# A change to a kernel

A Trainium2 kernel in Tile. Each change is traced through the code before it is run; then its result is given, and at the end why.

## The inputs

From the reference program:

~~~python
D_MODEL = 2048
BATCH = 1
SEQ = 256
DEPTH = 2
HEAD_DIM = 128
MIX_WIDTH = 2048
Q_BLOCK = 128
ROPE_THETA = 10000.0
EPS = 1e-6
MASKED = -1e30
FORCED = 1e9
NSA_HEADS = 8
NSA_KV_GROUPS = 2
NSA_CMP_LEN = 32
NSA_CMP_STRIDE = 16
NSA_CMP_HIDDEN = 256
NSA_SEL_LEN = 64
NSA_SEL_TOPN = 16
NSA_WINDOW = 512
DIFF_HEADS = 4
DIFF_QK_DIM = 64
DIFF_V_DIM = 128
DSA_HEADS = 12
DSA_KV_HEADS = 4
IDX_HEADS = 16
IDX_DIM = 64
DSA_TOPK_MAX = 256
MEM_HEADS = 4
MEM_LEN = 256
EVEN_SPLITS = (
    NSA_HEADS * HEAD_DIM,
    6 * NSA_KV_GROUPS * HEAD_DIM,
    NSA_HEADS * 3,
    NSA_HEADS * HEAD_DIM,
    DIFF_HEADS * 2 * DIFF_QK_DIM,
    DIFF_HEADS * 2 * DIFF_QK_DIM,
    DIFF_HEADS * DIFF_V_DIM,
    DIFF_HEADS * DIFF_V_DIM,
    MEM_HEADS * HEAD_DIM,
    MEM_HEADS * HEAD_DIM,
)
EVEN_IN = sum(EVEN_SPLITS)
ODD_IN = sum(ODD_SPLITS)
DEPTH_2 = 1
POOL_WIDTH = 1024
POOL_WINDOWS = (2, 4, 8, 16)
POOL_GROUPS = len(POOL_WINDOWS)
POOL_GROUP = POOL_WIDTH // POOL_GROUPS
def setup_inputs(seed=0):
    out = dict(first_inputs(seed))
    for name, value in second_inputs(seed + 1).items():
        if name != "x":
            out[name + "_2"] = value
    return out
def setup_inputs(seed=0):
    import zlib
    import numpy as np
    out = dict(_drawn_inputs(seed))
    spreads = {}
    factors = {'norm_gain': 3.049,
     'mem_norm_gain': 8.0,
     'mem_qk_gain': 8.0,
     'nsa_qk_gain': 8.0,
     'diff_qk_gain': 5.539,
     'diff_lambda': 7.103,
     'diff_subln_gain': 6.381,
     'dsa_qk_gain': 8.0,
     'g_mix_2': 4.806,
     'g_cross_2': 8.0,
     'g_mem_2': 8.0,
     'g_ffn_2': 64.0,
     'g_final_2': 7.839}
    for name, (base, spread) in spreads.items():
        noise = np.random.default_rng([zlib.crc32(name.encode()), seed]).standard_normal(out[name].shape)
        drawn = base * np.exp(spread * noise) if base else spread * noise
        out[name] = __import__('jax').numpy.asarray(drawn.astype(out[name].dtype))
    for name, factor in factors.items():
        out[name] = (out[name] * factor).astype(out[name].dtype)
    return out
~~~

## The kernel

This version passes the check below. Parts that the changes do not touch are left out, as marked.

~~~python
from collections import deque
from contextlib import ExitStack
import numpy as np
import concourse.bass as bass
import concourse.tile as tile
from concourse import mybir
from concourse._compat import with_exitstack
F32 = mybir.dt.float32
F32R = mybir.dt.float32r
BF = mybir.dt.bfloat16
I32 = mybir.dt.int32
U32 = mybir.dt.uint32
AF = mybir.ActivationFunctionType
OP = mybir.AluOpType
AX = mybir.AxisListType
# ... lines 16 to 18 left out
D = 2048
# ... lines 20 to 22 left out
NG, NGM0, MG, GMIX, GCROSS, GMEM, GFFN = 0, 1, 2, 3, 4, 5, 6
# ... lines 24 to 35 left out
def _constants():
    c = np.zeros((128, C_TOT), np.float32)
    def put(name, a):
        o, w = C_OFF[name]
        a = np.asarray(a, np.float32)
        a = a.reshape(a.shape[0], -1)
        c[:a.shape[0], o:o + w] = a
    put("ident", np.eye(128))
    for dim, nm in ((128, "128"), (64, "64")):
# ... lines 45 to 48 left out
        cs = np.concatenate([np.cos(ang), np.cos(ang)], 1).reshape(2, 128, dim).transpose(1, 0, 2)
        sn = np.concatenate([-np.sin(ang), np.sin(ang)], 1).reshape(2, 128, dim).transpose(1, 0, 2)
# ... lines 51 to 59 left out
    put("cmpmask", np.where(ok, 0.0, NEG).reshape(2, 128, 15).transpose(1, 0, 2))
# ... lines 61 to 66 left out
    put("fold", fold.reshape(128, 30))
# ... lines 68 to 70 left out
    put("dmul", n.reshape(2, 128, 256).transpose(1, 0, 2))
# ... lines 72 to 80 left out
    put("pool", pool.reshape(2, 128, 4, 256).transpose(1, 2, 0, 3))
    return c
class Piece:
    def __init__(self, gen):
        self.gen, self.wait, self.turn = gen, (), 0
        self.done, self.value = False, None
    def ready(self):
        return all(p.done for p in self.wait)
class Flow:
    WINDOW = 4
    def __init__(self):
        self.side = deque()
        self.turn = 0
        self.rate = 2
    def add(self, gen):
        p = Piece(gen)
        self.side.append(p)
        return p
    def pump(self, n=None):
        ready = []
        for p in self.side:
            if p.ready():
                ready.append(p)
# ... lines 104 to 106 left out
        for p in ready[:self.rate if n is None else n]:
# ... lines 108 to 115 left out
    def need(self, *pieces):
        while not all(p.done for p in pieces):
            assert self.pump(), "side work waits for work that is not there"
        return pieces[0].value if len(pieces) == 1 else [p.value for p in pieces]
    def finish(self):
        while self.side:
            assert self.pump(), "side work waits for work that is not there"
@with_exitstack
def stack_kernel(ctx: ExitStack, tc: tile.TileContext, io, upto=99, dbg=None):
    nc = tc.nc
# ... lines 126 to 132 stand in the diff
    ident = cp.tile([128, 128], F32, name="ident")
    nc.sync.dma_start(ident, io["consts"][:, :128])
    cst = lc.tile([128, C_OFF["dmul"][0] - 128], F32, name="cst")
    nc.sync.dma_start(cst, io["consts"][:, 128:C_OFF["dmul"][0]])
    def con(name, p=128):
        o, w = C_OFF[name]
        return cst[:p, o - 128:o - 128 + w]
    identb = lc.tile([128, 128], BF, name="identb")
    nc.vector.tensor_copy(identb, ident)
    causb = lc.tile([128, 128], BF, name="causb")
    nc.vector.tensor_copy(causb, con("causal"))
    gp = cp.tile([128, 7, KT], F32, name="gp")
    nc.sync.dma_start(gp, io["gains_p"])
    ones = lc.tile([128, 1], F32, name="ones")
    nc.gpsimd.memset(ones, 1.0)
    half_neg = cp.tile([128, 8], F32, name="half_neg")
    nc.gpsimd.memset(half_neg, -0.5)
    mg = lc.tile([128, 4], F32, name="mg")
    nc.sync.dma_start(mg, io["mem_gain_p"])
    mgain = lc.tile([128, 2], F32, name="mgain")
    for i in range(2):
        nc.vector.tensor_tensor(mgain[:, i:i + 1], mg[:, 2 * i:2 * i + 1], mg[:, 2 * i + 1:2 * i + 2],
# ... lines 155 to 178 stand in the diff
        nc.gpsimd.tensor_scalar(u[:p, :n], ss, inv_n, EPS, op0=OP.mult, op1=OP.add)
        nc.gpsimd.tensor_tensor(out, u[:p, :n], half_neg[:p, :n], op=OP.pow)
    def split_T(t, src, gain):
        if gain is None:
            nc.scalar.activation(t[:, 0, :], src, AF.Copy)
            nc.vector.tensor_tensor(t[:, 1, :], src, t[:, 0, :].bitcast(F32), op=OP.subtract)
        else:
            nc.scalar.activation(t[:, 0, :], src, AF.Copy, scale=gain)
            nc.vector.scalar_tensor_tensor(t[:, 1, :], src, gain, t[:, 0, :].bitcast(F32),
                                           op0=OP.mult, op1=OP.subtract)
    def row_scale(A, tot, bank):
        A.rstd = sp.tile([128, 2], F32, name="rstd", bufs=3)
        power_rstd(A.rstd, tot, 1.0 / D)
        pt = bank()
        for tb in range(2):
            nc.tensor.transpose(pt[:, tb * 128:(tb + 1) * 128],
                                A.rstd[:, tb:tb + 1].to_broadcast([128, 128]), ident)
# ... lines 196 to 208 stand in the diff
    def chunk_in(A, row, bank):
        c = len(A.T) // 4
        for kk in range(2):
            pt = bank(4)
            for j in range(2):
                for tb in range(2):
                    w = (2 * kk + j) * 128
                    nc.tensor.transpose(pt[:, 2 * j + tb, :], row[tb][:, w:w + 128], ident)
# ... lines 217 to 219 left out
        for tb in range(2):
            junk = sp.tile([128, 512], BF, name="junk", bufs=1)
            nc.scalar.activation(junk, row[tb], AF.Square, accum_out=A.ss[:, tb, c:c + 1])
        if c == 3:
            tot = sp.tile([128, 2], F32, name="xtot", bufs=2)
            nc.vector.tensor_reduce(tot, A.ss, axis=AX.X, op=OP.add)
            row_scale(A, tot, bank)
    def proj_N(blks, T, psum, order=None):
        P = [psum.tile([128, 512], F32, name="pp") for _ in range(2)]
        order = order or range(len(blks))
        for i, b in enumerate(order):
            hi, lo = split_block(blks[b])
            for part in range(2):
                for j in range(2):
                    h = T[2 * b + j]
                    w = slice(j * 512, (j + 1) * 512)
                    for tb in range(2):
                        t = slice(tb * 128, (tb + 1) * 128)
                        if part == 0:
                            mm(P[tb], h[:, 0, t], hi[:, w], i == 0 and j == 0, False)
                            mm(P[tb], h[:, 1, t], hi[:, w], False, False)
                        else:
                            mm(P[tb], h[:, 0, t], lo[:, w], False, i == len(blks) - 1 and j == 1)
            fl.pump()
        return P
    def proj_T(blks, T, psum, order=None):
        P = [psum.tile([128, 512], F32, name="pp").rearrange("p (j t) -> p j t", j=2) for _ in range(2)]
        order = order or range(len(blks))
        for i, b in enumerate(order):
            hi, lo = split_block(blks[b])
            for part in range(2):
                for j in range(2):
                    h = T[2 * b + j]
                    for c in range(4):
                        w = slice(j * 512 + c * 128, j * 512 + (c + 1) * 128)
                        o = P[c // 2][:, c % 2, :]
                        if part == 0:
                            mm(o, hi[:, w], h[:, 0, :], i == 0 and j == 0 and c % 2 == 0, False)
                            mm(o, hi[:, w], h[:, 1, :], False, False)
                        else:
                            mm(o, lo[:, w], h[:, 0, :], False, i == len(blks) - 1 and j == 1 and c % 2 == 1)
            fl.pump()
        return P
    def proj_small(src, n, hT, bank):
        hi, lo = [], []
# ... lines 265 to 267 left out
        while k < KT:
            m = min(per, KT - k)
            hi, lo = split_block(src[:, k * n:(k + m) * n])
            for j in range(m):
                w = slice(j * n, (j + 1) * n)
                mm(P, hi[:, w], hT[k][:, 0, :], k == 0, False)
                mm(P, hi[:, w], hT[k][:, 1, :], False, False)
                mm(P, lo[:, w], hT[k][:, 0, :], False, k == KT - 1)
                k += 1
        return P
    def blocks(name, c):
# ... lines 279 to 285 stand in the diff
        def bank(n=None):
            t = sd.tile([128, 512], F32, name="sd")
            return t if n is None else t.rearrange("p (a b) -> p a b", a=n)
        main = {"raw", "dv", "zr", "th", "xc", "xT", "vs", "vw", "kTs", "kTw", "rows", "rawT"}
        def t2(name):
            if name in main:
                return ap.tile([128, 512], F32, name=name, tag="t2m", bufs=12)
            return ap.tile([128, 512], F32, name=name, tag="t2s", bufs=12)
        def t4(name):
            return ap.tile([128, 1024], F32, name=name, tag="t4", bufs=8)
        def t2p(name):
            return t2(name).rearrange("p (j t) -> p j t", j=2)
        def evac_N(P, rstd, name="raw"):
            out = []
            for tb in range(2):
                r = t2(name)
                nc.scalar.activation(r, P[tb], AF.Copy, scale=rstd[:, tb:tb + 1])
                out.append(r)
            return out
        def head_rms(raw, nh, dim):
            ss = lc.tile([128, 8], F32, name="hss", bufs=4)
            for h in range(nh):
                junk = sp.tile([128, 512], BF, name="junk", bufs=1)
                nc.scalar.activation(junk[:, :dim], raw[:, h, :], AF.Square, accum_out=ss[:, h:h + 1])
            r = lc.tile([128, 8], F32, name="hr", bufs=4)
            power_rstd(r[:, :nh], ss[:, :nh], 1.0 / dim)
            return r
        def rope(out, raw, cg, sg, nh, dim):
            p = raw.shape[0]
# ... lines 315 to 317 left out
            nc.gpsimd.tensor_tensor(t1, raw, cg[:, None, :].to_broadcast([p, nh, dim]), op=OP.mult)
            nc.vector.tensor_tensor(ta[:, :, :half], raw[:, :, half:],
                                    sg[:, None, :half].to_broadcast([p, nh, half]), op=OP.mult)
            nc.vector.tensor_tensor(ta[:, :, half:], raw[:, :, :half],
                                    sg[:, None, half:].to_broadcast([p, nh, half]), op=OP.mult)
            nc.gpsimd.tensor_tensor(out, t1, ta, op=OP.add)
        def gain_tables(cg, sg, cos, sin, gain, nt, dim):
            p = cos.shape[0]
            half = dim // 2
            g = gain[:p, None, :].to_broadcast([p, nt, dim])
# ... lines 328 to 330 left out
        def transpose4(dst, src, nt, scale=None):
            pt = bank(4)
            for h in range(nt):
                nc.tensor.transpose(pt[:, h, :], src[:, h * 128:(h + 1) * 128], ident)
            if scale is None:
                nc.scalar.activation(dst, pt[:, :nt, :], AF.Copy)
            else:
                nc.scalar.activation(dst, pt[:, :nt, :], AF.Copy, scale=scale)
        def softmax_rows(S, n, W, sc, mult=None):
            m = lc.tile([128, 2], F32, name="smm", bufs=4)
            nc.vector.tensor_reduce(m[:, :n], S[:, :n, :W], axis=AX.X, op=OP.max)
# ... lines 342 to 348 left out
            for j in range(n):
                s = sc if isinstance(sc, float) else sc[:, j:j + 1]
                if mult is None:
                    nc.scalar.activation(p[:, j, :W], S[:, j, :W], AF.Exp, bias=nb[:, j:j + 1], scale=s,
                                         accum_out=l[:, j:j + 1])
                else:
                    nc.scalar.activation(p[:, j, :W], S[:, j, :W], AF.Exp, bias=nb[:, j:j + 1], scale=s)
                    nc.vector.scalar_tensor_tensor(p[:, j, :W], p[:, j, :W], 1.0, mult, op0=OP.mult,
                                                   op1=OP.mult, accum_out=l[:, j:j + 1])
# ... lines 358 to 363 left out
        def prob_T(pT, p, n, nsb, tb):
            pt = bank(4)
            for j in range(n):
                for sb in range(nsb):
                    nc.tensor.transpose(pt[:, j * nsb + sb, :], p[:, j, sb * 128:(sb + 1) * 128], ident)
            nc.scalar.activation(pT[:, :n, :nsb, tb * 128:(tb + 1) * 128],
                                 pt[:, :n * nsb, :].rearrange("p (j s) t -> p j s t", j=n), AF.Copy)
        def g_attn_head(qs, ks, sc, masks, causal, mult=None):
            pT = t4("pT").rearrange("p (j s t) -> p j s t", j=2, s=2)
            for tb in range(2):
                W = 128 * (tb + 1) if causal else 256
                t = slice(tb * 128, (tb + 1) * 128)
# ... lines 376 to 398 left out
        def z_in(P, bc):
            out = []
            for c in range(2):
                z = t2p("zr")
                nc.vector.tensor_tensor(z, P[c], bc[:, None, :].to_broadcast([128, 2, 256]), op=OP.mult)
                th = t2p("th")
                nc.scalar.activation(th, z, AF.Tanh, scale=0.5)
                nc.vector.scalar_tensor_tensor(th, th, 1.0, z, op0=OP.add, op1=OP.mult)
                out.append(th)
            return out
        class Mixed:
            def __init__(self, *order):
# ... lines 411 to 417 stand in the diff
                return self.T[k]
            def add(self, ks, gen):
                p = fl.add(gen)
                for k in ks:
                    self.piece[k] = p
            def gate(self, k, th, o):
                def gen():
                    yield [o]
# ... lines 426 to 429 left out
        def out_proj(name, Y, src, dst, nxt):
            for c in range(4):
                row = []
                for tb in range(2):
                    t = t2("xc")
                    nc.sync.dma_start(t, src[:, tb, c * 512:(c + 1) * 512])
                    row.append(t)
                P = proj_N(blocks(name, c), Y, pp, Y.order)
# ... lines 438 to 440 left out
                if nxt is not None:
                    chunk_in(nxt, row, bank)
        def g_prep(raw, dst, nh, dim, cg=None, sg=None, q_scale=None, rows_scale=False, scale=None, nt=4, rot=None):
            for tb in range(2):
# ... lines 445 to 448 left out
                src = raw[tb]
                if rot:
                    rot(src, tb)
                if cg is not None or rows_scale:
                    src = t2("qro")
                    o3 = src[:, :nh * dim].rearrange("p (h d) -> p h d", h=nh)
                    if cg is not None:
                        rope(o3, r3, cg[:, tb, :], sg[:, tb, :], nh, dim)
                        r3 = o3
                    if rows_scale:
                        nc.gpsimd.tensor_tensor(o3, r3, r[:, :nh, None].to_broadcast([128, nh, dim]), op=OP.mult)
                yield
                yield
                transpose4(dst[:, :, tb * 128:(tb + 1) * 128], src, nt, scale=scale)
                yield
        def heads4(name):
            return t4(name).rearrange("p (h t) -> p h t", h=4)
        def mem_kv(layer, A):
            raw = evac_N(proj_N(blocks("w_mem", 2 * layer), A.T, pp), A.rstd)
            kT = heads4("mkT")
            pk = fl.add(g_prep(raw, kT, 4, 128, rows_scale=True, scale=mgain[:, layer:layer + 1]))
            P = proj_N(blocks("w_mem", 2 * layer + 1), A.T, pp)
            v = t4("mv").rearrange("p (s c) -> p s c", s=2)
            for tb in range(2):
                nc.scalar.activation(v[:, tb, :], P[tb], AF.Copy, scale=A.rstd[:, tb:tb + 1])
            return kT, v, pk
        def mem_q(blks, A, mem):
            raw = evac_N(proj_N(blks, A.T, pp), A.rstd)
# ... lines 477 to 481 left out
            kT, v, pk = mem
            def pair(hh):
                hs = (2 * hh, 2 * hh + 1)
                yield [pq, pk]
                pT = yield from g_attn_head([qT[:, h, :] for h in hs], [kT[:, h, :] for h in hs],
                                            lambda tb: qs[:, tb, hs[0]:hs[0] + 2], None, False)
                return (yield from g_attn_out(
                    pT, [(lambda sb, h=h: v[:, sb, h * 128:(h + 1) * 128]) for h in hs], False))
            return [fl.add(pair(hh)) for hh in range(2)]
        def load_T(src):
            xs = []
            for b in range(4):
                for u in range(2):
                    t = t2("xT")
                    nc.sync.dma_start(t, src[b, :, u * 512:(u + 1) * 512])
                    xs.append(t)
            return xs
        def from_T(A, xs):
            acc = None
            for t in xs:
# ... lines 502 to 504 left out
            for t in xs:
                sq = t2("sq")
                nc.gpsimd.tensor_tensor(sq, t, t, op=OP.mult)
                if acc is None:
# ... lines 509 to 516 left out
            tot = sp.tile([128, 2], F32, name="xtot", bufs=2)
            nc.vector.tensor_copy(tot, ps[:, :2])
            row_scale(A, tot, bank)
        def layer0(la, xdst, nxt):
            M, X = Acts(MG), Acts(NG)
# ... lines 522 to 535 left out
            rstd, rbc = X.rstd, X.bc
# ... lines 537 to 558 left out
            for i in range(2):
                junk = sp.tile([128, 512], BF, name="junk", bufs=1)
# ... lines 561 to 585 left out
            def compress(kv):
# ... lines 587 to 616 left out
                ss = lc.tile([128, 8], F32, name="hss", bufs=4)
                for g in range(2):
                    junk = sp.tile([128, 512], BF, name="junk", bufs=1)
# ... lines 620 to 831 left out
        def layer1(la, X, mem1, xsrc, xdst, nxt):
            rstd, rbc = X.rstd, X.bc
# ... lines 834 to 840 left out
            for o in (0, 128):
# ... lines 842 to 844 left out
                tabs.append((cg, sg))
            def W_(c):
                return blocks("w_odd", c)
            iqT, iP = [], []
            def index_q(c):
                raw = evac_N(proj_N(W_(c), X.T, pp), rstd)
                iqT.append(heads4("iqT"))
                iP.append(fl.add(g_prep(raw, iqT[c], 8, 64, c64, s64)))
# ... lines 853 to 855 left out
            def g_index_k(Pg):
                nc.vector.tensor_copy(ikT, Pg)
                yield
                for tb in range(2):
                    t = slice(tb * 128, (tb + 1) * 128)
                    pt = bank(4)
                    nc.tensor.transpose(pt[:, 0, :80], ikT[:, t], ident[:80, :80])
                    ik = la.tile([128, 80], F32, name="ik", bufs=2)
                    nc.scalar.activation(ik, pt[:, 0, :80], AF.Copy, scale=rstd[:, tb:tb + 1])
# ... lines 865 to 871 left out
                    nc.tensor.transpose(pt[:, 0, :], ro.rearrange("p a d -> p (a d)"), ident)
# ... lines 873 to 875 left out
            iP.append(fl.add(g_index_k(proj_small(io["w_ik"], 80, X.T, bank))))
            index_q(1)
            selb = la.tile([128, 2, 256], BF, name="selb")
            def g_index(tb):
                yield iP
                t = slice(tb * 128, (tb + 1) * 128)
                W = 128 * (tb + 1)
                acc = la.tile([128, 256], F32, name="acc", bufs=2)
                for hh in range(8):
                    Ss = []
                    for j in range(2):
                        S = bank(2)
                        pr = slice(64 * j, 64 * j + 64)
                        mm(S[:, 0, :W], iqT[hh // 4][pr, hh % 4, t], kiT[pr, :W], True, True)
                        Ss.append(S)
# ... lines 891 to 909 left out
            raw = evac_N(proj_N(W_(2), X.T, pp), rstd)
            sP = [fl.add(g_index(tb)) for tb in (1, 0)]
            kP = fl.add(g_prep(raw, kT, 4, 128, *tabs[1], rows_scale=True))
            v = evac_N(proj_N(W_(3), X.T, pp), rstd, "dv")
            qsc = la.tile([128, 2, 12], F32, name="nqs")
            qT, qP = [None] * 3, [None] * 3
            def dsa_q(c):
                raw = evac_N(proj_N(W_(4 + c), X.T, pp), rstd)
# ... lines 918 to 931 left out
            mos = mem_q(W_(10), X, mem1)
            os = []
            for c in range(3):
                dsa_q(c)
                os += [fl.add(g_dsa(2 * c + u)) for u in range(2)]
            zm = z_in(proj_T(W_(11), X.T, pp), rbc)
            for c in range(2):
                Y.gate(12 + 2 * c, zm[c], mos[c])
            for c in range(3):
                z = z_in(proj_T(W_(7 + c), X.T, pp), rbc)
# ... lines 942 to 955 stand in the diff
            nc.sync.dma_start(posi, io["pos"])
            posf = lc.tile([128, 2], F32, name="posf", bufs=1)
            nc.vector.tensor_copy(posf, posi)
            ang = lc.tile([128, 2, 16], F32, name="ang", bufs=1)
            for tb in range(2):
                nc.vector.tensor_scalar(ang[:, tb, :], con("inv"), posf[:, tb:tb + 1], None, op0=OP.mult)
            cs = ap2.tile([128, 2, 2, 16], F32, name="cs")
            for f, shift in ((0, 0.25), (1, 0.0)):
# ... lines 964 to 967 left out
                src = ang
                for cc in _two_pi():
                    nc.vector.scalar_tensor_tensor(rr, kk, -cc, src, op0=OP.mult, op1=OP.add)
                    src = rr
# ... lines 972 to 977 left out
            nc.sync.dma_start(dmul, io["consts"][:, o:o + 512].rearrange("p (t s) -> p t s", t=2))
            dmask = ap2.tile([128, 2, 256], BF, name="dmask")
            nc.vector.tensor_scalar(dmask, dmul, 0.0, NEG, op0=OP.is_equal, op1=OP.mult)
            psc = ap2.tile([128, 8], F32, name="psc")
            nc.sync.dma_start(psc, io["pool_scale"])
            Y = Mixed(4, 5, 6, 7, 0, 1, 2, 3)
            def part_rope(raw, tb):
# ... lines 985 to 987 left out
                cb = cs[:, tb, 0, None, :].to_broadcast([128, 4, 16])
                sb = cs[:, tb, 1, None, :].to_broadcast([128, 4, 16])
# ... lines 990 to 997 left out
            def W_(c):
                return blocks("w_in2", c)
            kT, qT, v = [None] * 2, [None] * 2, [None] * 2
            kP, qP = [None] * 2, [None] * 2
            def dil_k(c):
                raw = evac_N(proj_N(W_(4 + c), X.T, pp), rstd)
                kT[c] = heads4("dkT")
                kP[c] = fl.add(g_prep(raw, kT[c], 4, 128, rot=part_rope))
            def dil_q(c):
                raw = evac_N(proj_N(W_(2 + c), X.T, pp), rstd)
                qT[c] = heads4("nqT")
                qP[c] = fl.add(g_prep(raw, qT[c], 4, 128, rot=part_rope))
            def dil_v(c):
                v[c] = evac_N(proj_N(W_(6 + c), X.T, pp), rstd, "dv")
# ... lines 1012 to 1022 left out
            def pool_in(c):
                pv = evac_N(proj_N(W_(c), X.T, pp), rstd, "dv")
                return pv, raw_block(io["w_pool"][c])
            def g_pool(g, pv, wpl):
                bm = t2p("bm")
                o = C_OFF["pool"][0] + g * 512
                nc.sync.dma_start(bm, io["consts"][:, o:o + 512].rearrange("p (s t) -> p s t", s=2))
# ... lines 1030 to 1032 left out
                for ct in range(2):
                    w = slice(gg * 256 + ct * 128, gg * 256 + (ct + 1) * 128)
# ... lines 1035 to 1037 left out
                nc.scalar.activation(mx, ps, AF.Copy)
                yield
                py = bank(2)
                for et in range(2):
                    for ct in range(2):
                        q = (2 * gg + ct) * 256 + et * 128
                        mm(py[:, et, :], wpl[:, q:q + 128], mx[:, ct, :], et == 0 and ct == 0, et == 1 and ct == 1)
                yield
                for et in range(2):
                    Y.put(2 * g + et, py[:, et, :], psc[:, 2 * g + et:2 * g + et + 1])
# ... lines 1048 to 1051 left out
                for i in (2 * c, 2 * c + 1):
                    Y.add([8 + 2 * i, 9 + 2 * i], g_dil(i))
            for c in range(2):
                p = pool_in(c)
                for g in (2 * c, 2 * c + 1):
                    Y.add([2 * g, 2 * g + 1], g_pool(g, *p))
            out_proj("w_out2", Y, xsrc, xdst, X2)
            if upto == 2:
                return
# ... lines 1061 to 1067 stand in the diff
            for c in range(2):
                nc.vector.tensor_tensor(ckT[:, 2 * c:2 * c + 2, :], P[c],
                                        M2.bc[:, None, :].to_broadcast([128, 2, 256]), op=OP.mult)
            P = proj_T(blocks("w_cross", 2), X2.T, pp)
            for c in range(2):
                nc.vector.tensor_tensor(cqT[:, 2 * c:2 * c + 2, :], P[c],
                                        X2.bc[:, None, :].to_broadcast([128, 2, 256]), op=OP.mult)
            Y = Mixed(0, 1)
            def g_cross(hh):
# ... lines 1077 to 1088 left out
            P = proj_N(blocks("w_cross", 1), M2.T, pp)
            for tb in range(2):
                nc.scalar.activation(cv[:, tb, :], P[tb], AF.Copy, scale=M2.rstd[:, tb:tb + 1])
            cvP.done = True
            out_proj("w_co", Y, xdst, xsrc, nxt)
        def dump(src):
            for c in range(4):
                for tb in range(2):
                    t = t2("xc")
# ... lines 1098 to 1104 stand in the diff
            return dump(xd0)
        with tc.tile_pool(name="ap1", bufs=1) as ap1:
            layer1(ap1, X1, mem1, xd0, xd1, XM if upto > 1 else None)
        if upto == 1:
            return dump(xd1)
        with tc.tile_pool(name="ap2", bufs=1) as ap2:
            mixer(ap2, XM, xd1, xd0, XC if upto > 2 else None, XP if upto > 3 else None)
# ... lines 1112 to 1121 stand in the diff
        scr = C[:, 64:, :].rearrange("p a b -> p (a b)")
        pos = [0]
        def carve(n):
            pos[0] += n
            assert pos[0] <= 64 * 256
            return scr[:, pos[0] - n:pos[0]]
        iota = pk.tile([128, 128], F32, name="iota")
        o = C_OFF["iota128"][0]
        nc.sync.dma_start(iota, io["consts"][:, o:o + 128])
        sk = carve(256).rearrange("p (a k) -> p a k", a=2)
        nc.sync.dma_start(sk, io["sub_keys"])
        eT = pk.tile([128, 3, 256], F32, name="eT")
        with ExitStack() as pu_stack:
            pu = pu_stack.enter_context(tc.tile_pool(name="pu", bufs=4, space=PSUM))
            pg = pu_stack.enter_context(tc.tile_pool(name="pg", bufs=2, space=PSUM))
            pq = pu_stack.enter_context(tc.tile_pool(name="pq", bufs=2, space=PSUM))
            qT = []
            for c in range(4):
                P = proj_T(blocks("w_pq", c), hT, pu)
                for u in range(2):
                    q = carve(512).rearrange("p (j t) -> p j t", j=2)
                    nc.vector.tensor_tensor(q, P[u], rbc[:, None, :].to_broadcast([128, 2, 256]), op=OP.mult)
# ... lines 1144 to 1156 left out
            def top16(v, i, src, tmp):
                iu = i.bitcast(U32)
                nc.vector.max(out=v[:, 0:8], in_=src)
                nc.vector.max_index(out=iu[:, 0:8], in_max=v[:, 0:8], in_values=src)
                nc.vector.match_replace(out=tmp, in_to_replace=v[:, 0:8], in_values=src, imm_value=-3e38)
# ... lines 1162 to 1165 left out
            def topk_steps():
                n = 0
                for tb in range(2):
                    t = slice(tb * 128, (tb + 1) * 128)
                    for hg in range(2):
                        st = []
                        for a in range(2):
# ... lines 1173 to 1176 left out
                            nc.scalar.activation(s, ps, AF.Copy)
                            st.append(s)
                        n += 1
                        for h in range(4):
# ... lines 1181 to 1184 left out
                            nc.gpsimd.tensor_tensor(
                                cd.rearrange("p (i j) -> p i j", i=16),
                                v12[tb][0][:, hh, :, None].to_broadcast([128, 16, 16]),
                                v12[tb][1][:, hh, None, :].to_broadcast([128, 16, 16]), op=OP.add)
                            yield from top16(scv[tb][:, hh, :], sci[tb][:, hh, :], cd, cd2)
                    e1, e2, gate = e12[tb]
                    nc.vector.tensor_scalar(e1.bitcast(U32), sci[tb].bitcast(U32), 4, None, op0=OP.logical_shift_right)
                    nc.vector.tensor_scalar(e2.bitcast(U32), sci[tb].bitcast(U32), 15, None, op0=OP.bitwise_and)
# ... lines 1193 to 1196 left out
                    io16 = iota[:, None, None, :16].to_broadcast([128, 4, 16, 16])
                    for a in range(2):
                        for hg in range(2):
                            hs = slice(4 * hg, 4 * hg + 4)
                            w = oh[hg]
                            nc.vector.tensor_tensor(w, c12[tb][a][:, hs, :, None].to_broadcast([128, 4, 16, 16]), io16,
                                                    op=OP.is_equal)
                            nc.gpsimd.tensor_tensor(w, w, f12[tb][a][:, hs, None, :].to_broadcast([128, 4, 16, 16]),
                                                    op=OP.mult)
                            yield
                            nc.vector.tensor_reduce(e12[tb][a][:, hs, :], w, axis=AX.X, op=OP.add)
                            yield
                    nc.vector.tensor_tensor(gate, scv[tb], scv[tb][:, :, 0:1].to_broadcast([128, 8, 16]), op=OP.subtract)
                    nc.scalar.activation(gate, gate, AF.Exp)
                    den = gt[tb]
                    nc.vector.tensor_reduce(den[:, :8], gate, axis=AX.X, op=OP.add)
                    nc.vector.reciprocal(den[:, 8:], den[:, :8])
                    nc.vector.tensor_tensor(gate, gate, den[:, 8:, None].to_broadcast([128, 8, 16]), op=OP.mult)
                    pt = pq.tile([128, 4, 128], F32, name="pq")
                    for a in range(3):
                        nc.tensor.transpose(pt[:, a, :], e12[tb][a].rearrange("p h k -> p (h k)"), ident)
                    nc.vector.tensor_copy(eT[:, :, t], pt[:, :3, :])
                    yield
            def u_block(e2, nt, pool_lo):
                P = pu.tile([128, 512], F32, name="pp")[:, :256]
                for b in range(2):
                    hi, lo = split_block(io["w_u"][e2, b], nc.gpsimd if pool_lo and b else None)
                    for j in range(8):
                        k = 8 * b + j
                        w = slice(j * 128, (j + 1) * 128)
                        mm(P, hi[:, w], hT[k][:, 0, :], k == 0, False)
                        mm(P, hi[:, w], hT[k][:, 1, :], False, False)
                    for j in range(8):
                        k = 8 * b + j
                        mm(P, lo[:, j * 128:(j + 1) * 128], hT[k][:, 0, :], False, k == KT - 1)
                a = pk.tile([128, 256], F32, name="ua", bufs=2)
                nc.vector.tensor_tensor(a, P, rbc, op=OP.mult)
                if nt < 256:
                    nc.scalar.activation(C[:, e2, nt:], a[:, nt:], AF.Gelu_apprx_tanh)
                if nt:
                    nc.scalar.activation(a[:, :nt], a[:, :nt], AF.Gelu_apprx_tanh)
                    nc.gpsimd.tensor_tensor(C[:, e2, :nt], C[:, e2, :nt], a[:, :nt], op=OP.mult)
# ... lines 1239 to 1250 left out
            def g_quad(q4, n):
                ps = pg.tile([128, 4, 128], F32, name="pg")
                for u in range(4):
                    t = 4 * q4 + u
                    oh1 = pk.tile([128, 128], F32, name="oh1", bufs=3)
                    nc.gpsimd.tensor_scalar(oh1, iota, eT[:, 0, t:t + 1], None, op0=OP.is_equal)
                    oh2 = pk.tile([128, 128], F32, name="oh2", bufs=3)
                    nc.vector.tensor_scalar(oh2, iota, eT[:, 1, t:t + 1], eT[:, 2, t:t + 1], op0=OP.is_equal, op1=OP.mult)
                    mm(ps[:, u, :], oh1, oh2, u == 0, u == 3)
                t4_ = slice(4 * q4, 4 * q4 + 4)
                pe_ = ps.rearrange("p t e -> p e t")
                nc.vector.tensor_tensor(C[:, :n, t4_], C[:, :n, t4_], pe_[:, :n, :], op=OP.mult)
                if n < 128:
                    nc.scalar.activation(C[:, n:, t4_], pe_[:, n:, :], AF.Copy)
            q4 = 0
            for e2 in range(n0, 128):
                u_block(e2, 4 * q4, False)
                while q4 < 64 and q4 * (126 - n0) < 64 * (e2 + 1 - n0):
                    g_quad(q4, e2 + 1)
                    q4 += 1
# ... lines 1271 to 1282 stand in the diff
                        o = py[tb][2 * b + j]
                        w = slice(j * 512, (j + 1) * 512)
                        mm(o, c2[:, 0, t], hi[:, w], e2 == 0, False)
                        mm(o, c2[:, 1, t], hi[:, w], False, False)
# ... lines 1287 to 1319 stand in the diff
        m, e = np.frexp(rest)
        c = float(np.ldexp(np.floor(np.ldexp(m, 9)), int(e) - 9))
        out.append(c)
        rest -= c
    out.append(float(np.float32(rest)))
    return out
def _blocks(w, cols):
    w = np.asarray(w)
    nk = w.shape[0] // 256
    return np.stack([w[:, c:c + 512].reshape(nk, 2, 128, 512).transpose(0, 2, 1, 3).reshape(nk, 128, 1024)
                     for c in cols])
def _prep(inp):
    a = {}
    def rows(v):
        return np.ascontiguousarray(v.reshape(2, 128, D).transpose(1, 0, 2))
    def pk(v):
        return v.reshape(KT, 128).T
    def colsT(v):
        return v.T.reshape(4, 4, 128, 256).transpose(0, 2, 1, 3).reshape(4, 128, 1024)
    a["x"] = rows(inp["x"][0])
    a["xT"] = colsT(inp["x"][0])
    a["memT"] = colsT(inp["mem"][0])
    a["mem2T"] = colsT(inp["mem_2"][0])
    a["consts"] = _constants()
    a["gains_p"] = np.stack([pk(inp["norm_gain"][0]), pk(inp["norm_gain"][1]), pk(inp["mem_norm_gain"]),
                             pk(inp["g_mix_2"][0]), pk(inp["g_cross_2"][0]), pk(inp["g_mem_2"][0]),
                             pk(inp["g_ffn_2"][0])], 1)
    a["mem_gain_p"] = np.ascontiguousarray(inp["mem_qk_gain"].reshape(4, 128).T)
    a["rows"] = np.concatenate([inp["nsa_qk_gain"][0].ravel(), inp["diff_qk_gain"][0].ravel(),
                                inp["diff_subln_gain"][0].ravel(), inp["diff_lambda"][0].ravel(),
                                inp["dsa_qk_gain"][0].ravel()])[None]
    wm = inp["mem_w_kv"]
    a["w_mem"] = np.concatenate([_blocks(wm[0], (0, 512)), _blocks(wm[1], (0, 512))])
    a["w_cross"] = np.concatenate([_blocks(inp["w_ck_2"][0], (0,)), _blocks(inp["w_cv_2"][0], (0,)),
                                   _blocks(inp["w_cq_2"][0], (0,))])
    we = inp["even_w_in"][0]
    a["w_even"] = _blocks(we, (1536, 2048, 1024, 0, 512, 5656, 3608, 4120, 4632, 2584, 3096, 5144, 6168))
    a["w_ag"] = np.ascontiguousarray(we[:, 2560:2584].reshape(KT, 128, 24).transpose(1, 0, 2)).reshape(128, KT * 24)
    a["w_out0"] = _blocks(inp["w_out"][0], (0, 512, 1024, 1536))
    a["cmp_w1"] = np.ascontiguousarray(
        inp["nsa_cmp_w1"][0].reshape(2, 8, 4, 128, 256).transpose(0, 1, 3, 2, 4)).reshape(2, 8, 128, 1024)
    a["cmp_w2"] = np.ascontiguousarray(inp["nsa_cmp_w2"][0].reshape(2, 2, 128, 128).transpose(2, 0, 1, 3))
    a["cmp_pe"] = np.ascontiguousarray(inp["nsa_cmp_pos"][0].transpose(2, 0, 1))
    wo = inp["odd_w_in"][0]
    a["w_odd"] = _blocks(wo, (2560, 3072, 1536, 2048, 0, 512, 1024, 3664, 4176, 4688, 5200, 5712))
    a["w_ik"] = np.ascontiguousarray(wo[:, 3584:3664].reshape(KT, 128, 80).transpose(1, 0, 2)).reshape(128, KT * 80)
    a["w_out1"] = _blocks(inp["w_out"][1], (0, 512, 1024, 1536))
    a["w_in2"] = _blocks(inp["w_in_2"][0], range(0, 4096, 512))
    a["w_pool"] = np.ascontiguousarray(
        inp["w_pool_2"][0].reshape(2, 2, 2, 128, 256).transpose(0, 3, 1, 2, 4)).reshape(2, 128, 1024)
    a["pool_scale"] = np.ascontiguousarray(inp["pool_scale_2"][0].reshape(8, 128).T)
    a["pos"] = np.ascontiguousarray(inp["positions_2"][0].reshape(2, 128).T)
    a["w_out2"] = _blocks(inp["w_out_2"][0], (0, 512, 1024, 1536))
    a["w_co"] = _blocks(inp["w_co_2"][0], (0, 512, 1024, 1536))
    a["w_pq"] = _blocks(inp["w_pq_2"][0], (0, 512, 1024, 1536))
# ... lines 1375 to 1381 stand in the diff
    import concourse.bacc as bacc
    nc = bacc.Bacc("TRN2", target_bir_lowering=False, num_devices=1)
    io = {k: nc.dram_tensor(k, v.shape, mybir.dt.from_np(v.dtype), kind="ExternalInput").ap()
          for k, v in arrays.items()}
    for nm in ("xd0", "xd1"):
        io[nm] = nc.dram_tensor(nm, (128, 2, D), F32, kind="Internal").ap()
    io["out"] = nc.dram_tensor("out_0_dram", (128, 2, D), F32, kind="ExternalOutput").ap()
    with tile.TileContext(nc, schedule_with_timeline_sim=True) as tc:
        stack_kernel(tc, io, upto)
    return nc
def kernel(**inputs):
# ... lines 1393 to 1396 left out
    return r.results[0]["out_0_dram"].transpose(1, 0, 2).reshape(1, 256, D)
~~~

## The check

Each version is built for the chip and then run in the instruction-level simulator with its race detector on. The run must end, and the outputs must be finite and agree with the reference within bounds. A version can fail by a data race, a semaphore race, a deadlock, NaN or inf, wrong values, a read of memory that it has not written, or a refusal by the build. The simulator fills memory that was never written with NaN and refuses most reads of bytes that still belong to an earlier tile. Tile gives a tile its slot at its first write; tiles of one tag take their slots in the order in which the code first writes them, while other ready work may be reordered; a deadlock over slots is found when the kernel is built.

## Change 1, to the kernel above

~~~diff
--- before.py
+++ after.py
@@ -126,7 +126,7 @@
     fl = Flow()
     cp = ctx.enter_context(tc.tile_pool(name="cp", bufs=1))
     sp = ctx.enter_context(tc.tile_pool(name="sp", bufs=4))
-    hp = ctx.enter_context(tc.tile_pool(name="hp", bufs=16))
+    hp = ctx.enter_context(tc.tile_pool(name="hp", bufs=8))
     lay = ctx.enter_context(ExitStack())
     W = {"pool": lay.enter_context(tc.tile_pool(name="wp", bufs=1)), "raw": 4, "hi": 2, "lo": 2}
     lc = lay.enter_context(tc.tile_pool(name="lc", bufs=1))
@@ -155,24 +155,28 @@
                                 op=OP.mult)
     def mm(out, lhsT, rhs, start, stop):
         nc.tensor.matmul(out, lhsT=lhsT, rhs=rhs, start=start, stop=stop, skip_group_check=True)
-    def raw_block(src):
+    def raw_block(src, pool=None):
         n = src.shape[1]
-        raw = W["pool"].tile([128, 1024], F32, name="wr", bufs=W["raw"])[:, :n]
+        if pool is None:
+            raw = W["pool"].tile([128, 1024], F32, name="wr", bufs=W["raw"])[:, :n]
+        else:
+            raw = pool.tile([128, 1024], F32, name="hT")
         nc.sync.dma_start(raw, src)
         return raw
-    def split_block(src, lo_eng=None):
+    def split_block(src, lo_eng=None, pool=None):
         n = src.shape[1]
-        raw = raw_block(src)
+        raw = raw_block(src, pool)
         hi = W["pool"].tile([128, 1024], F32R, name="wh", bufs=W["hi"])[:, :n]
         nc.scalar.activation(hi, raw, AF.Copy)
         lo = W["pool"].tile([128, 1024], F32R, name="wl", bufs=W["lo"])[:, :n]
         (lo_eng or nc.vector).tensor_tensor(lo, raw, hi.bitcast(F32), op=OP.subtract)
         return hi, lo
     ring = [0]
-    def new_T():
-        ring[0] += 1
-        pool = hp if (ring[0] - 1) % 26 < 16 else W["yp"]
-        return pool.tile([128, 2, 256], F32R, name="hT")
+    def new_pair(pool=None):
+        if pool is None:
+            ring[0] += 1
+            pool = hp if (ring[0] - 1) % 13 < 8 else W["yp"]
+        return pool.tile([128, 2, 2, 256], F32R, name="hT")
     def power_rstd(out, ss, inv_n):
         u = sp.tile([128, 8], F32, name="pr", bufs=4)
         p, n = ss.shape
@@ -196,13 +200,15 @@
         A.bc = sp.tile([128, 256], F32, name="rbc", bufs=3)
         nc.vector.tensor_copy(A.bc, pt[:, :256])
     class Acts:
-        def __init__(self, gsel, pool=None):
-            self.gsel, self.pool = gsel, pool
+        def __init__(self, gsel, pair=new_pair):
+            self.gsel, self.pair = gsel, pair
             self.T = []
             self.rstd = self.bc = None
             self.ss = sp.tile([128, 2, 4], F32, name="xss", bufs=5)
         def new(self):
-            self.T.append(self.pool.tile([128, 2, 256], F32R, name="hT") if self.pool else new_T())
+            if len(self.T) % 2 == 0:
+                self.two = self.pair()
+            self.T.append(self.two[:, len(self.T) % 2])
             return self.T[-1]
         def gain(self):
             return gp[:, self.gsel, len(self.T) - 1:len(self.T)]
@@ -279,7 +285,7 @@
         a = io[name]
         return [a[c, b] for b in range(a.shape[1])]
     with lay:
-        W["yp"] = lay.enter_context(tc.tile_pool(name="yp", bufs=10))
+        W["yp"] = lay.enter_context(tc.tile_pool(name="yp", bufs=5))
         ap = lay.enter_context(tc.tile_pool(name="ap", bufs=1))
         pp = lay.enter_context(tc.tile_pool(name="pp", bufs=4, space=PSUM))
         sd = lay.enter_context(tc.tile_pool(name="sd", bufs=4, space=PSUM))
@@ -411,7 +417,9 @@
                 self.order = order
                 self.T, self.piece = [None] * KT, [None] * KT
             def put(self, k, src, gain=None):
-                self.T[k] = new_T()
+                if k % 2 == 0:
+                    self.two = new_pair()
+                self.T[k] = self.two[:, k % 2]
                 split_T(self.T[k], src, gain)
             def __getitem__(self, k):
                 fl.need(self.piece[k])
@@ -942,14 +950,6 @@
                 for u in range(2):
                     Y.gate(4 * c + 2 * u, z[u], os[2 * c + u])
             out_proj("w_out1", Y, xsrc, xdst, nxt)
-        class Pairs:
-            def __init__(self):
-                self.left = []
-            def tile(self, shape, dt, name):
-                if not self.left:
-                    t = t4("mhT").bitcast(F32R).rearrange("p (k a t) -> p k a t", k=2, a=2)
-                    self.left = [t[:, 1], t[:, 0]]
-                return self.left.pop()
         def mixer(ap2, X, xsrc, xdst, X2, nxt):
             rstd = X.rstd
             posi = lc.tile([128, 2], I32, name="posi", bufs=1)
@@ -1061,7 +1061,7 @@
             ckT = ap2.tile([128, 4, 256], F32, name="ckT")
             cv = ap2.tile([128, 2, 512], F32, name="cv")
             cqT = ap2.tile([128, 4, 256], F32, name="cqT")
-            M2 = Acts(GMEM, Pairs())
+            M2 = Acts(GMEM, lambda: t4("mhT").bitcast(F32R).rearrange("p (k a t) -> p k a t", k=2, a=2))
             mx = load_T(io["mem2T"])
             from_T(M2, mx)
             P = proj_T(blocks("w_cross", 0), M2.T, pp)
@@ -1098,7 +1098,7 @@
                     nc.sync.dma_start(t, src[:, tb, c * 512:(c + 1) * 512])
                     nc.sync.dma_start(io["out"][:, tb, c * 512:(c + 1) * 512], t)
         xd0, xd1 = io["xd0"], io["xd1"]
-        X1, XM, XC, XP = Acts(NGM0), Acts(GMIX), Acts(GCROSS), Acts(GFFN, hp)
+        X1, XM, XC, XP = Acts(NGM0), Acts(GMIX), Acts(GCROSS), Acts(GFFN, lambda: new_pair(hp))
         with tc.tile_pool(name="ap0", bufs=1) as ap0:
             mem1 = layer0(ap0, xd0, X1 if upto > 0 else None)
         if upto == 0:
@@ -1112,10 +1112,10 @@
         if upto <= 3:
             return dump(xd0 if upto == 2 else xd1)
         hT, rbc = XP.T, XP.bc
-    peer(nc, tc, io, xd1, hT, rbc, hp, sp, W, ident, mm, split_block, proj_T, blocks, power_rstd, upto)
-def peer(nc, tc, io, xd, hT, rbc, hp, sp, W, ident, mm, split_block, proj_T, blocks, power_rstd, upto):
+    peer(nc, tc, io, xd1, hT, rbc, hp, sp, W, ident, mm, split_block, proj_T, blocks, power_rstd, new_pair, upto)
+def peer(nc, tc, io, xd, hT, rbc, hp, sp, W, ident, mm, split_block, proj_T, blocks, power_rstd, new_pair, upto):
     with ExitStack() as es:
-        W.update(pool=es.enter_context(tc.tile_pool(name="wp2", bufs=1, reuse_waits="tile")), raw=3, hi=2, lo=2)
+        W.update(pool=es.enter_context(tc.tile_pool(name="wp2", bufs=1, reuse_waits="tile")), raw=4, hi=2, lo=2)
         cpool = es.enter_context(tc.tile_pool(name="Cp", bufs=1, reuse_waits="tile"))
         pk = es.enter_context(tc.tile_pool(name="pk", bufs=1, reuse_waits="tile"))
         C = cpool.tile([128, 128, 256], F32, name="C")
@@ -1271,12 +1271,21 @@
             assert q4 == 64
         py_pool = es.enter_context(tc.tile_pool(name="py", bufs=1, space=PSUM, reuse_waits="tile"))
         py = [[py_pool.tile([128, 512], F32, name=f"py{tb}{d}") for d in range(4)] for tb in range(2)]
+        xg = C[:, :24, :].rearrange("p (a c) t -> p a (c t)", a=3)
         for e2 in range(128):
-            c2 = pk.tile([128, 2, 256], F32R, name="c2", bufs=2)
+            if e2 == 104:
+                for tb in range(2):
+                    nc.sync.dma_start(xg[:, tb, :], xd[:, tb, :])
+                nc.sync.dma_start(xg[:, 2, :], io["g_final"].to_broadcast([128, D]))
+            c2 = new_pair(hp)[:, 0]
             nc.scalar.activation(c2[:, 0, :], C[:, e2, :], AF.Copy)
             nc.vector.tensor_tensor(c2[:, 1, :], C[:, e2, :], c2[:, 0, :].bitcast(F32), op=OP.subtract)
+            ws = []
             for b in range(2):
-                hi, lo = split_block(io["w_v"][:, e2 * D + b * 1024:e2 * D + (b + 1) * 1024])
+                ws.append(split_block(io["w_v"][e2, b], None, hp if (2 * e2 + b) % 10 >= 4 and e2 < 120 else None))
+                if e2 == 127:
+                    continue
+                hi, lo = ws[b]
                 for tb in range(2):
                     t = slice(tb * 128, (tb + 1) * 128)
                     for j in range(2):
@@ -1287,33 +1296,36 @@
                 for tb in range(2):
                     t = slice(tb * 128, (tb + 1) * 128)
                     for j in range(2):
-                        mm(py[tb][2 * b + j], c2[:, 0, t], lo[:, j * 512:(j + 1) * 512], False, e2 == 127)
-        xs = []
-        ss = sp.tile([128, 2, 4], F32, name="xss", bufs=5)
-        for c in range(4):
-            for tb in range(2):
-                t = hp.tile([128, 512], F32, name="hT")
-                nc.sync.dma_start(t, xd[:, tb, c * 512:(c + 1) * 512])
-                nc.vector.tensor_tensor(t, t, py[tb][c], op=OP.add)
-                junk = sp.tile([128, 512], BF, name="junk", bufs=1)
-                nc.scalar.activation(junk, t, AF.Square, accum_out=ss[:, tb, c:c + 1])
-                xs.append(t)
-        if upto == 4:
+                        mm(py[tb][2 * b + j], c2[:, 0, t], lo[:, j * 512:(j + 1) * 512], False, False)
+        for tb in range(2):
+            t = slice(tb * 128, (tb + 1) * 128)
+            y, g = xg[:, tb, :].rearrange("p (c n) -> p c n", c=4), xg[:, 2, :].rearrange("p (c n) -> p c n", c=4)
+            ss = sp.tile([128, 2, 4], F32, name="xss", bufs=5)[:, 0, :]
             for c in range(4):
-                for tb in range(2):
-                    nc.sync.dma_start(io["out"][:, tb, c * 512:(c + 1) * 512], xs[2 * c + tb])
-            return
-        tot = sp.tile([128, 2], F32, name="xtot", bufs=2)
-        nc.vector.tensor_reduce(tot, ss, axis=AX.X, op=OP.add)
-        rstd = sp.tile([128, 2], F32, name="rstd", bufs=3)
-        power_rstd(rstd, tot, 1.0 / D)
-        for c in range(4):
-            g = hp.tile([128, 512], F32, name="hT")
-            nc.sync.dma_start(g, io["g_final"][:, c * 512:(c + 1) * 512].to_broadcast([128, 512]))
-            for tb in range(2):
-                t = xs[2 * c + tb]
-                nc.vector.scalar_tensor_tensor(t, t, rstd[:, tb:tb + 1], g, op0=OP.mult, op1=OP.mult)
-                nc.sync.dma_start(io["out"][:, tb, c * 512:(c + 1) * 512], t)
+                hi, lo = ws[c // 2]
+                w = slice(c % 2 * 512, (c % 2 + 1) * 512)
+                mm(py[tb][c], c2[:, 0, t], hi[:, w], False, False)
+                mm(py[tb][c], c2[:, 1, t], hi[:, w], False, False)
+                mm(py[tb][c], c2[:, 0, t], lo[:, w], False, True)
+                nc.vector.tensor_tensor(y[:, c, :], y[:, c, :], py[tb][c], op=OP.add)
+                if upto > 4:
+                    junk = sp.tile([128, 512], BF, name="junk", bufs=1)
+                    nc.scalar.activation(junk, y[:, c, :], AF.Square, accum_out=ss[:, c:c + 1])
+                    nc.gpsimd.tensor_tensor(y[:, c, :], y[:, c, :], g[:, c, :], op=OP.mult)
+            if upto > 4:
+                tot = sp.tile([128, 2], F32, name="xtot", bufs=2)[:, :1]
+                nc.vector.tensor_reduce(tot, ss, axis=AX.X, op=OP.add)
+                rstd = sp.tile([128, 2], F32, name="rstd", bufs=3)[:, :1]
+                power_rstd(rstd, tot, 1.0 / D)
+                for c in range(4):
+                    if c % 2:
+                        nc.vector.tensor_scalar(y[:, c, :], y[:, c, :], rstd, None, op0=OP.mult)
+                    else:
+                        nc.scalar.activation(y[:, c, :], y[:, c, :], AF.Copy, scale=rstd)
+                    if c % 2:
+                        nc.sync.dma_start(io["out"][:, tb, (c - 1) * 512:(c + 1) * 512], xg[:, tb, (c - 1) * 512:(c + 1) * 512])
+            else:
+                nc.sync.dma_start(io["out"][:, tb, :], xg[:, tb, :])
 def _two_pi():
     out, rest = [], 2.0 * np.pi
     for _ in range(3):
@@ -1375,7 +1387,7 @@
     a["sub_keys"] = np.ascontiguousarray(np.stack([inp["sub_keys_1_2"][0].T, inp["sub_keys_2_2"][0].T], 1))
     a["w_u"] = np.ascontiguousarray(
         inp["w_u_2"][0].reshape(128, 128, 2, 8, 128).transpose(1, 2, 4, 3, 0)).reshape(128, 2, 128, 1024)
-    a["w_v"] = inp["w_v_2"][0].reshape(128, 128 * D)
+    a["w_v"] = inp["w_v_2"][0].reshape(128, 128, 2, 1024).transpose(1, 2, 0, 3)
     a["g_final"] = inp["g_final_2"][None]
     return {k: np.ascontiguousarray(v) for k, v in a.items()}
 def build(arrays, upto=99):
~~~

### Trace

1. Hunks in order.
   - `hp` goes from 16 to 8 buffers.
   - `raw_block` and `split_block` gain a `pool` argument, and `new_T` becomes `new_pair` with shape `[128, 2, 2, 256]`.
   - `Acts` takes a `pair` callable and hands out halves.
   - `yp` goes from 10 to 5 buffers.
   - `Mixed.put` takes halves through `self.two`.
   - `Pairs` is removed. M2 now uses a lambda over `t4`, and XP a lambda over `new_pair(hp)`.
   - `peer` receives `new_pair`. `wp2` raw goes from 3 to 4.
   - `c2` moves from `pk` to `hp`, some `w_v` blocks land in `hp`, and C rows 0 to 23 become `xg`.
   - The last trip of the down projection merges with the final norm. The host layout of `w_v` changes.

2. Space. An old hT tile is 2*256*4 = 2048 bytes per partition and a pair is 4096. `hp` was 16*2048 = 32768 and is 8*4096 = 32768. `yp` was 10*2048 = 20480 and is 5*4096 = 20480. In `peer`, the extra `wr` buffer adds 1024*4 = 4096, and the removed `c2` with two buffers frees 2*2048 = 4096. `[128,1024]` F32 under `hT` is 4096, equal to a pair. `xg` lives inside C. The sum is unchanged, so space closes.

3. Does the ring in pairs deadlock where singles did not? Old: 26 tiles, 16 in `hp`. New: 13 pairs, 8 in `hp`. M takes pairs 1-8 (hp). X takes 9-13 (yp) and 14-16 (hp). Layer 0's Y takes 17-21 (hp) and 22-24 (yp). X1 takes 25, 26 (yp) and 27-32 (hp). While Y is live, 13-8 = 5 pairs are free, which is X1's tiles 0 to 9; before it was 26-16 = 10 tiles, the same boundary. The sixth pair of X1, in chunk 2, waits for Y's last reads in chunk 3, exactly where tile 10 waited before. Chunk 3's projection needs no X1 tile, so it can go ahead of the waiting writes. Every 16-tile group is even, so the boundaries match throughout.

4. The cross stage. XC is pairs 57-64: ring positions 4-7 (hp) and 8-11 (yp). Y is pairs 65 and 66: position 12 (yp) and 0 (hp), taking `Mixed(0, 1)` as two blocks, hence four tiles. XP asks for 8 from `hp`. Seven are free once XC is dead after `cqT`. The eighth is first written in the second half of chunk 3's `chunk_in`, after the last matmul over Y. It closes.

5. Can `self.two` be overwritten between an even and an odd put? `g_pool` does `for et in range(2): Y.put(2 * g + et, ...)` with no yield inside, and 2*g is even. The bodies of `gate`, `g_dil` and `g_cross` are partly left out; the printed keys `12 + 2 * c`, `4 * c + 2 * u` and `[8 + 2 * i, 9 + 2 * i]` are all even-first pairs. Nothing printed splits a pair. The verdict does not lean on the hidden bodies.

6. Acts. With `len(self.T)` = 0, a pair is taken and half 0 appended; at 1, half 1 of the same pair; at 15, half 1 of the eighth. `self.two[:, i]` is `[128, 2, 256]`, so `h[:, 0, t]` still holds. The M2 lambda gives k=2, a=2, t=256 from 1024 columns, and the old pop also returned half 0 first. Writes to both halves stay tracked on one tile.

7. The `hp` slots in the down projection. hT's eight pairs stay live until the last `u_block`. `c2` at e2=0 then takes the first released slot. Raw blocks in `hp`: 2*e2+b mod 10 in 4..9, so e2=2, 3, 4 use both b, e2=5 and 6 neither. At e2=119, 238 and 239 mod 10 are 8 and 9, so both go to `hp`; from 120 none do. Could allocation in code order wedge? A raw in `hp` is released after its own `hi` and `lo`, and `c2(e2)` after the matmuls of e2. Each depends only on earlier work plus `wh`/`wl` slots freed by earlier matmuls. Eight slots hold at least two whole trips, so no cycle.

8. Layout of `w_v`. Old: row p, column e2*2048 + b*1024 + n. New: reshape to [p, e2, b, n], transposed to [e2, b, p, n]. `io["w_v"][e2, b]` is `[128, 1024]` with the same elements, and `src.shape[1]` is 1024 as the unsliced raw tile needs.

9. `xg`. `C[:, :24, :]` is 24*256 = 6144 = 3*2048 columns, and a=3 gives c=8, 8*256 = 2048. Rows 0-23 are last read by `c2` at e2=0..23. The DMA at e2=104 comes after those in code, so the write-after-read is ordered by Tile. Later `c2` reads take rows 104-127, disjoint. `scr` starts at row 64. The three loads fill all 6144 columns; `xd[:, tb, :]` is `[128, 2048]`, and `g_final` is `[1, 2048]` broadcast on the source side, which the Trainium skill's DMA page allows ("A source may repeat"). The source is `xd1`, written by `out_proj("w_co", Y, xdst, xsrc, nxt)` with xsrc = xd1. No unwritten byte is read.

10. The last trip. At e2=127 both blocks go into `ws`, then `continue`. Held at once: two `wh` and two `wl`, and the pools have two of each. No third is requested. For c=0..3: `ws[c // 2]`, columns c%2*512, bank `py[tb][c]`, three matmuls hi*hi, lo*hi, hi*lo. The earlier loop uses `py[tb][2 * b + j]`, so bank and columns agree. Start is true only at e2=0, so the sum continues; stop is true on the final matmul. No addend is lost or doubled.

11. PSUM collisions in the tail. VectorE reads `py[0][0]` while TensorE writes `py[0][1]`. The PSUM page counts a collision per bank and quadrant; each `py` tile is 512*4 = 2048 bytes, one bank, and eight tiles fill eight banks. The read of one bank waits on its own last matmul. It closes.

12. Operands. The add has one PSUM input. GpSimd's multiply takes `y` and `g`, both SBUF. `ss` is `[128, 4]`, all four columns written by `accum_out` before `tensor_reduce` to `tot` `[128, 1]`. `power_rstd` unpacks (128, 1) and uses `half_neg[:128, :1]`. The `tensor_scalar` and ACT Copy take a `[128, 1]` F32 scale. All partitions start at 0.

13. Order on `y`. Add, Square, times `g`, then times rstd. Square is traced before GpSimd overwrites `y`, so the write waits for it. The result is (x + y)*g*rstd, with rstd from the ungained sum: same mathematics. The DMA at c=1 covers columns 0-1023 and at c=3 columns 1024-2047, each after both scalings. All output bytes are written.

14. Names. `new_pair(hp)` does not touch `W["yp"]`, which is closed by then. The `peer` call and definition list `new_pair` in the same place.

15. No fault was found. The riskiest new access is the DMA into C rows 0-23, closed by `c2`'s reads of those rows preceding `if e2 == 104`; next is the shared `self.two`, closed where visible by the yield-free loop in `g_pool`. The forecast is a pass.

Verdict before the run: it passes the check (chance of passing: 84 in 100).

### Result

The version passed the check.

## Why change 1 passed

A near version deadlocked:

~~~text
DeadlockException: Deadlock detected!
Tile hT_29515 (needed by I-29516, InstDMACopy from kernel.py::1312) is waiting for a slot of tag 'hT' (without tag= or offset=, a tile's tag is its name) of pool 'hp' (bufs=8); all of that tag's slots are held by hT_29469, hT_29474, hT_29479, hT_29484, hT_29489, hT_29494, hT_29499, hT_29504.
If the tiles on a line above must be live at the same time, raise bufs= for their tag or give some of them another tag.
  line 1395, in kernel: nc = build(arrays)
  line 1389, in build: with tile.TileContext(nc, schedule_with_timeline_sim=True) as tc:
~~~

From that version to this one:

~~~diff
--- before.py
+++ after.py
@@ -1272,10 +1272,19 @@
         py_pool = es.enter_context(tc.tile_pool(name="py", bufs=1, space=PSUM, reuse_waits="tile"))
         py = [[py_pool.tile([128, 512], F32, name=f"py{tb}{d}") for d in range(4)] for tb in range(2)]
+        xg = C[:, :24, :].rearrange("p (a c) t -> p a (c t)", a=3)
         for e2 in range(128):
+            if e2 == 104:
+                for tb in range(2):
+                    nc.sync.dma_start(xg[:, tb, :], xd[:, tb, :])
+                nc.sync.dma_start(xg[:, 2, :], io["g_final"].to_broadcast([128, D]))
             c2 = new_pair(hp)[:, 0]
             nc.scalar.activation(c2[:, 0, :], C[:, e2, :], AF.Copy)
             nc.vector.tensor_tensor(c2[:, 1, :], C[:, e2, :], c2[:, 0, :].bitcast(F32), op=OP.subtract)
+            ws = []
             for b in range(2):
-                hi, lo = split_block(io["w_v"][e2, b], None, hp if (2 * e2 + b) % 10 >= 4 and e2 < 120 else None)
+                ws.append(split_block(io["w_v"][e2, b], None, hp if (2 * e2 + b) % 10 >= 4 and e2 < 120 else None))
+                if e2 == 127:
+                    continue
+                hi, lo = ws[b]
                 for tb in range(2):
                     t = slice(tb * 128, (tb + 1) * 128)
@@ -1288,31 +1297,34 @@
                     t = slice(tb * 128, (tb + 1) * 128)
                     for j in range(2):
-                        mm(py[tb][2 * b + j], c2[:, 0, t], lo[:, j * 512:(j + 1) * 512], False, e2 == 127)
-        xs = []
-        ss = sp.tile([128, 2, 4], F32, name="xss", bufs=5)
-        for c in range(4):
-            for tb in range(2):
-                t = hp.tile([128, 1024], F32, name="hT")[:, :512]
-                nc.sync.dma_start(t, xd[:, tb, c * 512:(c + 1) * 512])
-                nc.vector.tensor_tensor(t, t, py[tb][c], op=OP.add)
-                junk = sp.tile([128, 512], BF, name="junk", bufs=1)
-                nc.scalar.activation(junk, t, AF.Square, accum_out=ss[:, tb, c:c + 1])
-                xs.append(t)
-        if upto == 4:
+                        mm(py[tb][2 * b + j], c2[:, 0, t], lo[:, j * 512:(j + 1) * 512], False, False)
+        for tb in range(2):
+            t = slice(tb * 128, (tb + 1) * 128)
+            y, g = xg[:, tb, :].rearrange("p (c n) -> p c n", c=4), xg[:, 2, :].rearrange("p (c n) -> p c n", c=4)
+            ss = sp.tile([128, 2, 4], F32, name="xss", bufs=5)[:, 0, :]
             for c in range(4):
-                for tb in range(2):
-                    nc.sync.dma_start(io["out"][:, tb, c * 512:(c + 1) * 512], xs[2 * c + tb])
-            return
-        tot = sp.tile([128, 2], F32, name="xtot", bufs=2)
-        nc.vector.tensor_reduce(tot, ss, axis=AX.X, op=OP.add)
-        rstd = sp.tile([128, 2], F32, name="rstd", bufs=3)
-        power_rstd(rstd, tot, 1.0 / D)
-        for c in range(4):
-            g = hp.tile([128, 1024], F32, name="hT")[:, :512]
-            nc.sync.dma_start(g, io["g_final"][:, c * 512:(c + 1) * 512].to_broadcast([128, 512]))
-            for tb in range(2):
-                t = xs[2 * c + tb]
-                nc.vector.scalar_tensor_tensor(t, t, rstd[:, tb:tb + 1], g, op0=OP.mult, op1=OP.mult)
-                nc.sync.dma_start(io["out"][:, tb, c * 512:(c + 1) * 512], t)
+                hi, lo = ws[c // 2]
+                w = slice(c % 2 * 512, (c % 2 + 1) * 512)
+                mm(py[tb][c], c2[:, 0, t], hi[:, w], False, False)
+                mm(py[tb][c], c2[:, 1, t], hi[:, w], False, False)
+                mm(py[tb][c], c2[:, 0, t], lo[:, w], False, True)
+                nc.vector.tensor_tensor(y[:, c, :], y[:, c, :], py[tb][c], op=OP.add)
+                if upto > 4:
+                    junk = sp.tile([128, 512], BF, name="junk", bufs=1)
+                    nc.scalar.activation(junk, y[:, c, :], AF.Square, accum_out=ss[:, c:c + 1])
+                    nc.gpsimd.tensor_tensor(y[:, c, :], y[:, c, :], g[:, c, :], op=OP.mult)
+            if upto > 4:
+                tot = sp.tile([128, 2], F32, name="xtot", bufs=2)[:, :1]
+                nc.vector.tensor_reduce(tot, ss, axis=AX.X, op=OP.add)
+                rstd = sp.tile([128, 2], F32, name="rstd", bufs=3)[:, :1]
+                power_rstd(rstd, tot, 1.0 / D)
+                for c in range(4):
+                    if c % 2:
+                        nc.vector.tensor_scalar(y[:, c, :], y[:, c, :], rstd, None, op0=OP.mult)
+                    else:
+                        nc.scalar.activation(y[:, c, :], y[:, c, :], AF.Copy, scale=rstd)
+                    if c % 2:
+                        nc.sync.dma_start(io["out"][:, tb, (c - 1) * 512:(c + 1) * 512], xg[:, tb, (c - 1) * 512:(c + 1) * 512])
+            else:
+                nc.sync.dma_start(io["out"][:, tb, :], xg[:, tb, :])
 def _two_pi():
     out, rest = [], 2.0 * np.pi
~~~

The easiest place to break was the tail's demand on `hp`, which the change halves to `bufs=8` while each slot grows to 4096 bytes.

In the near version the loop over c and tb allocates 4*2 = 8 tiles `hT` and appends each to `xs`. Past the `upto == 4` return, each is next read by `scalar_tensor_tensor(t, t, rstd[:, tb:tb + 1], g, ...)` and then by its output DMA; the former needs `g`, also an `hT` of `hp`. That is a ninth tile for eight slots, and no earlier one can be released before it. The message shows this: eight holders, hT_29469 to hT_29504, and hT_29515 waiting for I-29516, an InstDMACopy. It is the load of `g`: counted from the hunk header `-1288,31` of the diff above, line 1312 of the near version is `nc.sync.dma_start(g, io["g_final"]...)`. The kernel before the change used the same scheme under `bufs=16`, where eight `xs` tiles and four `g` tiles make twelve.

The passing version removes both from the tag: `xg = C[:, :24, :].rearrange(...)` holds two residual rows and the gain, 3*2048 = 6144 columns. Rows 0 to 23 have had their last `c2` reads before `if e2 == 104`, and Tile orders the overwrite after them.

The deciding rule comes from the message: a tag's simultaneously live tiles must not exceed its bufs. The near version gave no program.

On a chip. No chip run of this version is shown, and a pass in the simulator leaves that open.

The trace in hindsight. The forecast was right. Step 9 decided it: it shows that the residual and gain live in C rows 0 to 23, already consumed by e2=104. Step 7 covers the other `hp` users: three tiles in a trip at most, six for two trips, within eight. The trace did not set the removed tail's nine live tiles against the new eight slots, which is the count the near run exposes, so the purpose of `xg` went unstated. Step 5 rested partly on left-out bodies of `gate`, `g_dil` and `g_cross`; the pass settles, for the simulator, that no pair is mishandled there, and that the ring of steps 3 and 4 does not wedge.

To carry over. When a pool's bufs are lowered because its tiles are enlarged, recount every later user of that tag, small slices included: tiles kept in a list until one more tile of the same tag arrives need a slot each plus that one.
